# A change to a kernel

A Trainium2 kernel in Tile for eight cores. Each change is traced through the code before it is run; then its result is given, and at the end why.

## The inputs

From the reference program:

~~~python
D_MODEL = 1024
BATCH = 1
SEQ = 256
DEPTH = 2
N_A_LAYERS = DEPTH // 2
N_B_LAYERS = DEPTH - N_A_LAYERS
HEAD_DIM = 64
DIFF_HEADS = D_MODEL // (2 * HEAD_DIM)
MOBA_HEADS = D_MODEL // HEAD_DIM
D_FF = 2816
ROPE_THETA = 10000.0
MOBA_BLOCK = 256
MOBA_TOPK = 3
DIFF_Q_CHUNK = 128
MOBA_Q_CHUNK = 64
FFN_RESIDUAL_SCALE = 0.5
NORM_EPS = 1e-6
kernel_name = "yoco_diffattn_moba_macaron_sandwich"
_drawn_inputs = setup_float32
def setup_float32(seed: int = 0) -> dict:
    key = jax.random.key(0)
    ks = jax.random.split(key, 16)
    f32 = jnp.float32
    nrm = lambda k, shape, s: jax.random.normal(k, shape, f32) * s
    gain = lambda k, shape: 1.0 + 0.05 * jax.random.normal(k, shape, f32)
    return {
        "x": jax.random.normal(ks[0], (BATCH, SEQ, D_MODEL), f32),
        "ffn_norm": gain(ks[1], (DEPTH, 2, 2, D_MODEL)),
        "ffn_w_in": nrm(ks[2], (DEPTH, 2, D_MODEL, 2 * D_FF), D_MODEL ** -0.5),
        "ffn_w_out": nrm(ks[3], (DEPTH, 2, D_FF, D_MODEL), D_FF ** -0.5),
        "mix_norm": gain(ks[4], (DEPTH, 2, D_MODEL)),
        "diff_w_qkv": nrm(ks[5], (N_A_LAYERS, D_MODEL, 3 * D_MODEL), D_MODEL ** -0.5),
        "diff_lambda": nrm(ks[6], (N_A_LAYERS, 4, HEAD_DIM), 0.1),
        "diff_subln": gain(ks[7], (N_A_LAYERS, 2 * HEAD_DIM)),
        "diff_w_o": nrm(ks[8], (N_A_LAYERS, D_MODEL, D_MODEL), D_MODEL ** -0.5),
        "kv_norm": gain(ks[9], (D_MODEL,)),
        "kv_w": nrm(ks[10], (D_MODEL, 2 * D_MODEL), D_MODEL ** -0.5),
        "moba_w_q": nrm(ks[11], (N_B_LAYERS, D_MODEL, D_MODEL), D_MODEL ** -0.5),
        "moba_w_o": nrm(ks[12], (N_B_LAYERS, D_MODEL, D_MODEL), D_MODEL ** -0.5),
    }
def setup_float32(seed=0):
    import zlib
    import numpy as np
    out = dict(_drawn_inputs(seed))
    spreads = {}
    factors = {}
    for name, (base, spread) in spreads.items():
        noise = np.random.default_rng([zlib.crc32(name.encode()), seed]).standard_normal(out[name].shape)
        drawn = base * np.exp(spread * noise) if base else spread * noise
        out[name] = __import__('jax').numpy.asarray(drawn.astype(out[name].dtype))
    for name, factor in factors.items():
        out[name] = (out[name] * factor).astype(out[name].dtype)
    return out
def setup_inputs():
    return {k: jnp.asarray(v).astype(jnp.bfloat16) for k, v in setup_float32(0).items()}
~~~

## The kernel

This version passes the check below. Lines that stand in the diff are not repeated here, as marked.

~~~python
import numpy as np
from contextlib import ExitStack
from concourse import mybir, bass
BF = mybir.dt.bfloat16
F32 = mybir.dt.float32
ALU = mybir.AluOpType
ACT = mybir.ActivationFunctionType
AX = mybir.AxisListType
GROUPS = [list(range(8))]
CORES = ("core_a", "core_b", "hbm")
D = 1024
FF = 352
# ... lines 13 to 18 stand in the diff
        "diff_w_o": (None, CORES, None),
        "moba_w_q": (None, None, CORES),
        "moba_w_o": (None, CORES, None),
    }
def rope_np():
    pos = np.arange(256, dtype=np.float32)
    inv = (1.0 / (10000.0 ** (np.arange(0, 64, 2, dtype=np.float32) / 64))).astype(np.float32)
    ang = pos[:, None] * inv[None, :]
    ang = np.concatenate([ang, ang], -1)
    c, s = np.cos(ang), np.sin(ang)
    s = s.copy()
    s[:, :32] *= -1.0
    t = np.stack([np.stack([c * 0.125, c], 1), np.stack([s * 0.125, s], 1)], 1)
    return np.ascontiguousarray(t.reshape(2, 128, 256).transpose(1, 0, 2).astype(np.float32))
def kernel(tc, ins, outs):
    nc = tc.nc
    v, s, pe, gp = nc.vector, nc.scalar, nc.tensor, nc.gpsimd
    import ml_dtypes
    cst = np.zeros((128, 128 + 256 + 16 + 8), np.float32)
    cst[:, 0:128] = np.eye(128)
    m = np.zeros((128, 256), np.float32)
    i = np.arange(128)
    m[:, 128:] = np.where(i[None, :] <= i[:, None], 0.0, -1e30)
    cst[:, 128:384] = m
    cst[np.arange(128), 384 + np.arange(128) % 16] = 1.0
    cst[:, 400:408] = 1.0
    cst_d = nc.inline_tensor(cst.astype(ml_dtypes.bfloat16), name="cst_tab")
    cf = np.zeros((128, 16 + 128 + 8), np.float32)
    cf[0:16, 0:16] = np.eye(16)
    cf[:, 16:144] = 1.0
    cf[:, 144:147] = np.array([4.0, 2.0, 0.0]) / D
    cf[:, 147:150] = np.array([-0.5, -1.0, 0.0])
    cf_d = nc.inline_tensor(cf, name="cf_tab")
    rope_d = nc.inline_tensor(rope_np(), name="rope_tab")
    with ExitStack() as st:
        W = st.enter_context(tc.sbuf_pool(name="wts", bufs=1))
        K = st.enter_context(tc.sbuf_pool(name="keep", bufs=1))
        T = st.enter_context(tc.sbuf_pool(name="tmp", bufs=2))
# ... lines 57 to 85 stand in the diff
        wqkv = W.tile([128, 8, 3, 128], BF, name="wqkv")
        wo = W.tile([128, D], BF, name="wo")
# ... lines 88 to 127 stand in the diff
        ones = cb[:, 400:401]
        id16 = cfs[0:16, 0:16]
        ones16 = cfs[0:16, 16:144]
        vk = cfs[:, 144:147]
        vp_ = cfs[:, 147:150]
        qz = [[K.tile([128, 2, 128], BF, name=f"qz{a}{g}") for g in range(2)] for a in range(2)]
        kT = K.tile([128, 256], BF, name="kT")
        vv_ = [K.tile([128, 128], BF, name=f"v{g}") for g in range(2)]
        kT2 = K.tile([128, 256], BF, name="kT2")
        vv2 = [K.tile([128, 2, 128], BF, name=f"v2{g}") for g in range(2)]
        for t_ in vv2 + qz[0] + qz[1]:
            gp.memset(t_[:], 0.0)
        def rs3(ss, n, k, name):
            vv = T.tile([n, 2], F32, tag=f"rv{n}", name=name + "v")
            v.scalar_tensor_tensor(out=vv[:, 0:k], in0=ss.to_broadcast([n, k]) if k > 1 else ss, scalar=EPS * D, in1=vk[:n, 0:k], op0=ALU.add, op1=ALU.mult)
            r = T.tile([n, 2], F32, tag=f"rr{n}", name=name + "r")
            gp.tensor_tensor(out=r[:, 0:k], in0=vv[:, 0:k], in1=vp_[:n, 0:k], op=ALU.pow)
            return r
        def rs1(ss, n, scale, name):
            vv = T.tile([n, 1], F32, tag=f"sv{n}", name=name + "v")
            v.tensor_scalar(out=vv[:], in0=ss, scalar1=scale, scalar2=EPS, op0=ALU.mult, op1=ALU.add)
# ... lines 149 to 161 stand in the diff
            ss = T.tile([128, 1], F32, tag="xss", name="xss")
# ... lines 163 to 178 stand in the diff
            s.copy(out=xr[:], in_=tp[:])
            xres[g] = xr
        nlam = K.tile([128, 1], F32, name="nlam")
        def lam():
            lp = K.tile([128, 2, 64], F32, name="lp")
            lv4 = lamv[:].rearrange("p (a b) d -> p a b d", b=2)
            v.tensor_tensor(out=lp[:], in0=lv4[:, :, 0, :], in1=lv4[:, :, 1, :], op=ALU.mult)
            ls = K.tile([128, 2], F32, name="ls")
            v.tensor_reduce(out=ls[:], in_=lp[:], axis=AX.X, op=ALU.add)
# ... lines 188 to 199 stand in the diff
            semi[0] += 1
            inc = cc.remote_dma_broadcast_einops(dst[:], src, remote_sem=sm, **kw)
# ... lines 202 to 278 stand in the diff
                s.copy(out=xs[:, 0:512], in_=tp[:, 0:512])
                v.tensor_copy(xs[:, 512:1024], tp[:, 512:1024])
                bcast(recv_o[g], xs[:], repeat="R p f -> S (R p) f")
                nc.sync.dma_start(out=outs[0][0, g * 128:(g + 1) * 128, :], in_=recv_o[g][:])
# ... lines 283 to 300 stand in the diff
            t2 = T.tile([128, nh, 64], F32, tag=f"t2{nh}", name=name + "2")
            cs, sn = tab
            rc = r[:, 0:1]
            v.scalar_tensor_tensor(out=t1[:], in0=ps, scalar=rc, in1=cs, op0=ALU.mult, op1=ALU.mult)
            for e in range(2):
                o = slice(e * 32, e * 32 + 32)
                i_ = slice(32 - e * 32, 64 - e * 32)
                v.scalar_tensor_tensor(out=t2[:, :, o], in0=ps[:, :, i_], scalar=rc, in1=sn[:, :, o], op0=ALU.mult, op1=ALU.mult)
            v.tensor_tensor(out=out, in0=t1[:], in1=t2[:], op=ALU.add)
        def tab(g, q):
            tb = rope[:, g].rearrange("p (a q d) -> p a q d", a=2, q=2)
# ... lines 312 to 318 stand in the diff
            nm = T.tile([128, 2], F32, tag="nm", name="nm")
            v.tensor_reduce(out=nm[:], in_=sc[:, :, :nk], axis=AX.X, op=ALU.max, negate=True)
            sm = T.tile([128, 2], F32, tag="sm", name="sm")
            pr = T.tile([128, 2, 256], BF, tag="pr", name="pr")
            for h in range(2):
                s.activation(out=pr[:, h, :nk], in_=sc[:, h, :nk], func=ACT.Exp, bias=nm[:, h:h + 1], scale=1.0, accum_out=sm[:, h:h + 1])
            rc = T.tile([128, 2], F32, tag="rc", name="rc")
            v.reciprocal(out=rc[:], in_=sm[:])
            return pr, rc
        def diag(col, name):
            d = T.tile([128, 128], BF, tag="dg", bufs=4, name=name)
            v.tensor_scalar(out=d[:], in0=ident, scalar1=col, scalar2=None, op0=ALU.mult)
            return d
# ... lines 332 to 338 stand in the diff
                    s.activation(out=o, in_=y[:], func=ACT.Copy, scale=1.0 if scale is None else scale)
                elif scale is None:
                    v.tensor_copy(o, y[:])
                else:
                    v.tensor_scalar(out=o, in0=y[:], scalar1=scale, scalar2=None, op0=ALU.mult)
            a2a(recv_a[b][g], ys[:])
        def qz_ev(qT, src):
# ... lines 346 to 352 stand in the diff
            psv = ps[:, 0:256].rearrange("p (h d) -> p h d", d=64)
# ... lines 354 to 425 stand in the diff
            oT = T.tile([128, 128], BF, tag="oT", name="oT2")
            v.tensor_copy(oT[:], op[:])
            yield
            y_out(b, g, oT, wo2, None)
        def post(k, half):
            t = hpost if half else gT
            return t[:, :, k].unsqueeze(2).to_broadcast([128, 8, 16])
        posts = [post(1, True), post(9, False), post(3, True), post(5, True), post(11, False), post(7, True)]
        def main(b, g):
            if b in (0, 2, 3, 5):
                n = {0: 0, 2: 1, 3: 2, 5: 3}[b]
                h = None if b == 0 else recv_h[b - 1][g]
                r = r0[g] if b == 0 else recv_r[b - 1][g]
                yield from ffn(b, n, g, h, r)
            elif b == 1:
                yield from diff(b, g, recv_h[0][g], recv_r[0][g])
# ... lines 442 to 480 stand in the diff
            pass
~~~

## The check

Each version is built for the chip and then run in the instruction-level simulator with its race detector on. The run must end, and the outputs must be finite and agree with the reference within bounds. A version can fail by a data race, a semaphore race, a deadlock, NaN or inf, wrong values, a read of memory that it has not written, or a refusal by the build. The simulator fills memory that was never written with NaN and refuses most reads of bytes that still belong to an earlier tile. Tile gives a tile its slot at its first write; tiles of one tag take their slots in the order in which the code first writes them, while other ready work may be reordered; a deadlock over slots is found when the kernel is built.

## Change 1, to the kernel above

~~~diff
--- before.py
+++ after.py
@@ -13,6 +13,7 @@
 EPS = 1e-6
 LAM_INIT = 0.2
 KS = (128, 128, 96)
+LIM = 3
 def input_shard_spec():
     return {
         "ffn_w_out": (None, None, CORES, None),
@@ -57,29 +58,33 @@
         P = st.enter_context(tc.psum_pool(name="ps", bufs=1))
         def pt(shape, dt, tag, bufs, name):
             return P.tile(shape, dt, tag=tag, bufs=bufs, name=name)
-        def gu(shape, dt, name):
-            return pt(shape, dt, "gu", 4, name)
+        def gu(shape, dt, name, tag="gate"):
+            return pt(shape, dt, tag, 2 if tag in ("y", "st") else 1, name)
         recv_a = [[K.tile([128, D], BF, name=f"ra{b}_{g}") for g in range(2)] for b in range(6)]
         recv_h = [[K.tile([128, 128, 8], BF, name=f"rh{b}_{g}") for g in range(2)] for b in range(5)]
         recv_r = [[K.tile([128, 1 if b in (0, 3) else 2], F32, name=f"rr{b}_{g}") for g in range(2)] for b in range(5)]
         recv_o = [K.tile([128, D], BF, name=f"ro{g}") for g in range(2)]
         allrecv = [t[:] for q in (recv_a, recv_h, recv_r) for r in q for t in r] + [t[:] for t in recv_o]
+        warm = K.tile([128, 256], BF, name="warm")
+        v.memset(warm[:], 0.0)
+        tw = K.tile([128, 1], F32, name="tw")
+        s.activation(out=tw[:], in_=warm[:, 0:1], func=ACT.Tanh)
+        def dummy(n):
+            t = gu([128, 256], F32, "dum", "y")
+            for _ in range(n):
+                pe.matmul(t[:], lhsT=warm[:, 0:128], rhs=warm[:], start=True, stop=True)
         xt = [K.tile([128, D], BF, name=f"xt{g}") for g in range(2)]
         for g in range(2):
             nc.sync.dma_start(out=xt[g][:], in_=ins["x"][0, g * 128:(g + 1) * 128, :])
         cb = K.tile([128, 408], BF, name="cb")
         nc.scalar.dma_start(out=cb[:], in_=cst_d[:, :])
-        gr = K.tile([14, D], BF, name="gr")
-        v.memset(gr[:], 0.0)
-        nc.scalar.dma_start(out=gr[0:8, :], in_=ins["ffn_norm"].rearrange("a b c d -> (a b c) d"))
+        ga = K.tile([8, D], BF, name="ga")
+        nc.scalar.dma_start(out=ga[:], in_=ins["ffn_norm"].rearrange("a b c d -> (a b c) d"))
         pid = nc.partition_id()
         cc = st.enter_context(tc.collective(replica_groups=GROUPS, shared_outs=allrecv, sems=34))
         sems = list(cc.sems)
         cfs = K.tile([128, 152], F32, name="cfs")
         nc.scalar.dma_start(out=cfs[:], in_=cf_d[:, :])
-        nc.scalar.dma_start(out=gr[8:12, :], in_=ins["mix_norm"].rearrange("a b d -> (a b) d"))
-        nc.scalar.dma_start(out=gr[12:13, :], in_=ins["kv_norm"].rearrange("(a d) -> a d", a=1))
-        nc.scalar.dma_start(out=gr[13:14, 0:128], in_=ins["diff_subln"][:, :])
         xo = [K.tile([16, D], BF, name=f"xo{g}") for g in range(2)]
         w_in = [W.tile([128, 8, 2, FF], BF, name=f"w_in{n}") for n in range(4)]
         w_out = [W.tile([128, 3, D], BF, name=f"w_out{n}") for n in range(4)]
@@ -88,40 +93,50 @@
         wkv = W.tile([128, 8, 2, 128], BF, name="wkv")
         wq2 = W.tile([128, 8, 128], BF, name="wq2")
         wo2 = W.tile([128, D], BF, name="wo2")
-        def load_in(n):
+        loads = []
+        def ld(out, in_, lim):
+            i_ = nc.sync.dma_start(out=out, in_=in_)
+            if lim:
+                tc.add_manual_dep(i_.ins, loads[-lim].ins.name, mybir.DependencyInfo(mybir.DependencyClass.Sync, mybir.DependencyReason.DATA))
+            loads.append(i_)
+        def load_in(n, lim, step=1):
             src = ins["ffn_w_in"][n // 2, n % 2].rearrange("(c p) (u f) -> p c u f", p=128, u=2)
-            for c in range(8):
-                nc.sync.dma_start(out=w_in[n][:, c], in_=src[:, c, :, bass.ds(pid * FF, FF)])
-        def load_out(n):
+            for c in range(0, 8, step):
+                ld(w_in[n][:, c:c + step], src[:, c:c + step, :, bass.ds(pid * FF, FF)], lim)
+        def load_out(n, lim):
             src = ins["ffn_w_out"][n // 2, n % 2]
             for k, kk in enumerate(KS):
-                nc.sync.dma_start(out=w_out[n][:kk, k, :], in_=src[k * 128:k * 128 + kk, :])
-        load_in(0)
+                ld(w_out[n][:kk, k, :], src[k * 128:k * 128 + kk, :], lim)
+        def load_qkv(dst, src, nu, lim):
+            src = src.rearrange("(c p) (u f) -> p c u f", p=128, u=nu)
+            for u in range(nu):
+                for h in range(2):
+                    ld(dst[:, h * 4:h * 4 + 4, u, :], src[:, h * 4:h * 4 + 4, u, bass.ds(pid * 128, 128)], lim)
+        load_in(0, 0)
+        load_out(0, 0)
+        gb = K.tile([6, D], BF, name="gb")
+        v.memset(gb[:], 0.0)
         for g in range(2):
             nc.scalar.dma_start(out=xo[g][:], in_=ins["x"][0, bass.ds(pid * 16 + g * 128, 16), :])
+        nc.scalar.dma_start(out=gb[0:4, :], in_=ins["mix_norm"].rearrange("a b d -> (a b) d"))
+        nc.scalar.dma_start(out=gb[4:5, :], in_=ins["kv_norm"].rearrange("(a d) -> a d", a=1))
+        nc.scalar.dma_start(out=gb[5:6, 0:128], in_=ins["diff_subln"][:, :])
         rope = K.tile([128, 2, 256], F32, name="rope")
         nc.scalar.dma_start(out=rope[:], in_=rope_d[:, :, :])
         lamv = K.tile([128, 4, 64], BF, name="lamv")
         nc.scalar.dma_start(out=lamv[:], in_=ins["diff_lambda"][0].rearrange("a d -> (a d)").partition_broadcast(128).rearrange("p (a d) -> p a d", a=4))
-        load_out(0)
-        qsrc = ins["diff_w_qkv"][0].rearrange("(c p) (u f) -> p c u f", p=128, u=3)
-        for u in range(3):
-            for h in range(2):
-                nc.sync.dma_start(out=wqkv[:, h * 4:h * 4 + 4, u, :], in_=qsrc[:, h * 4:h * 4 + 4, u, bass.ds(pid * 128, 128)])
-        nc.sync.dma_start(out=wo[:], in_=ins["diff_w_o"][0])
-        load_in(1)
-        load_out(1)
-        load_in(2)
-        load_out(2)
-        ksrc = ins["kv_w"].rearrange("(c p) (u f) -> p c u f", p=128, u=2)
-        for u in range(2):
-            for h in range(2):
-                nc.sync.dma_start(out=wkv[:, h * 4:h * 4 + 4, u, :], in_=ksrc[:, h * 4:h * 4 + 4, u, bass.ds(pid * 128, 128)])
+        load_qkv(wqkv, ins["diff_w_qkv"][0], 3, LIM)
+        ld(wo[:], ins["diff_w_o"][0], LIM)
+        load_in(1, LIM)
+        load_out(1, LIM)
+        load_in(2, LIM)
+        load_out(2, LIM)
+        load_qkv(wkv, ins["kv_w"], 2, LIM)
         for h in range(2):
-            nc.sync.dma_start(out=wq2[:, h * 4:h * 4 + 4, :], in_=ins["moba_w_q"][0].rearrange("(c p) f -> p c f", p=128)[:, h * 4:h * 4 + 4, :])
-        nc.sync.dma_start(out=wo2[:], in_=ins["moba_w_o"][0])
-        load_in(3)
-        load_out(3)
+            ld(wq2[:, h * 4:h * 4 + 4, :], ins["moba_w_q"][0].rearrange("(c p) f -> p c f", p=128)[:, h * 4:h * 4 + 4, :], LIM)
+        ld(wo2[:], ins["moba_w_o"][0], LIM)
+        load_in(3, LIM)
+        load_out(3, LIM)
         ident = cb[:, 0:128]
         mask = cb[:, 128:384]
         sel = cb[:, 384:400]
@@ -149,13 +164,16 @@
             r = T.tile([n, 1], F32, tag=f"sr{n}", name=name + "r")
             gp.tensor_tensor(out=r[:], in0=vv[:], in1=vp_[:n, 0:1], op=ALU.pow)
             return r
-        gT_ps = pt([128, 8, 16], BF, "r", 2, "gT_ps")
-        for c in range(8):
-            pe.transpose(gT_ps[:, c, 0:14], gr[:, c * 128:(c + 1) * 128], ident[:14, :14])
         gT = K.tile([128, 8, 16], F32, name="gT")
-        v.tensor_copy(gT[:, :, 0:14], gT_ps[:, :, 0:14])
         hpost = K.tile([128, 8, 16], F32, name="hpost")
-        v.tensor_scalar(out=hpost[:, :, 0:14], in0=gT[:, :, 0:14], scalar1=0.5, scalar2=None, op0=ALU.mult)
+        def gains(src, n, off):
+            ps = gu([128, 8, 8], BF, "gT_ps", "st")
+            for c in range(8):
+                pe.transpose(ps[:, c, 0:n], src[:, c * 128:(c + 1) * 128], ident[:n, :n])
+            v.tensor_copy(gT[:, :, off:off + n], ps[:, :, 0:n])
+        def gains2():
+            gains(gb, 6, 8)
+            v.tensor_scalar(out=hpost[:, :, 0:8], in0=gT[:, :, 0:8], scalar1=0.5, scalar2=None, op0=ALU.mult)
         xres = [None, None]
         h0, r0 = [], []
         def start(g):
@@ -163,16 +181,18 @@
             junk = T.tile([128, D], BF, tag="junk", name="junk")
             s.activation(out=junk[:], in_=xt[g][:], func=ACT.Square, accum_out=ss[:])
             h = K.tile([128, 8, 128], BF, name=f"h0_{g}")
-            tp = gu([128, 8, 128], BF, "tp")
+            tp = gu([128, 8, 128], BF, "tp", ("yT", "hp")[g])
             for c in range(8):
                 pe.transpose(tp[:, c, :], xt[g][:, c * 128:(c + 1) * 128], ident)
+            if g == 0:
+                gains(ga, 8, 0)
             for hf in range(2):
                 sl = slice(hf * 4, hf * 4 + 4)
                 v.tensor_tensor(out=h[:, sl], in0=tp[:, sl], in1=gT[:, sl, 0].unsqueeze(2).to_broadcast([128, 4, 128]), op=ALU.mult)
             h0.append(h)
             r0.append(rs3(ss[:], 128, 2, "x0"))
         def own(g):
-            tp = pt([128, 8, 16], BF, "r", 2, "tpo")
+            tp = gu([128, 8, 16], BF, "tpo", "st")
             for c in range(8):
                 pe.transpose(tp[:, c, :], xo[g][:, c * 128:(c + 1) * 128], ident[:16, :16])
             xr = T.tile([128, 8, 16], F32, tag=f"xres{g}", name="xr0")
@@ -188,12 +208,9 @@
             le = K.tile([128, 2], F32, name="le")
             s.activation(out=le[:], in_=ls[:], func=ACT.Exp)
             v.tensor_scalar(out=nlam[:], in0=le[:, 1:2], scalar1=le[:, 0:1], scalar2=-LAM_INIT, op0=ALU.subtract, op1=ALU.add)
-        def fold(wt, k, x=1.0):
-            for c in range(8):
+        def fold(wt, k, cs, x=1.0):
+            for c in cs:
                 v.tensor_scalar(out=wt[:, c], in0=wt[:, c], scalar1=gT[:, c, k:k + 1], scalar2=x, op0=ALU.mult, op1=ALU.mult)
-        def fold_diff():
-            fold(wqkv, 8, 2.0)
-            v.tensor_scalar(out=wo[:], in0=wo[:], scalar1=gT[:, 0, 13:14], scalar2=1.0 - LAM_INIT, op0=ALU.mult, op1=ALU.mult)
         semi = [0]
         def bcast(dst, src, **kw):
             sm = sems[semi[0]]
@@ -202,77 +219,87 @@
             cc.wait_inc(sm, inc, acquire=[dst[:]])
         def a2a(dst, src):
             bcast(dst, src, rearrange="R (S p) f -> S (R p) f")
+        def inproj(n, ts, hvs, u, cs):
+            for c in cs:
+                for t, hv in zip(ts, hvs):
+                    pe.matmul(t[:, :FF], lhsT=hv(c), rhs=w_in[n][:, c, u, :], start=(c == 0), stop=(c == 7))
+        pre0 = {}
+        def first():
+            tags = (("gate", "up"), ("y", "y"))
+            for g in range(2):
+                pre0[g] = [gu([128, 512], F32, "i0", tags[g][u]) for u in range(2)]
+            for c in range(8):
+                for g in range(2):
+                    for u in range(2):
+                        pe.matmul(pre0[g][u][:, :FF], lhsT=h0[g][:, c, :], rhs=w_in[0][:, c, u, :], start=(c == 0), stop=(c == 7))
         def ffn(b, n, g, h, r):
-            def hv(c):
-                return h0[g][:, c, :] if b == 0 else h[:, :, c]
-            gt = gu([128, 512], F32, "gate")
-            up = gu([128, 512], F32, "up")
             if b == 0:
-                for c in range(8):
-                    for u, t in ((0, gt), (1, up)):
-                        pe.matmul(t[:, :FF], lhsT=hv(c), rhs=w_in[n][:, c, u, :], start=(c == 0), stop=(c == 7))
+                gt, up = pre0[g]
             else:
-                for u, t in ((0, gt), (1, up)):
-                    for c in range(8):
-                        pe.matmul(t[:, :FF], lhsT=hv(c), rhs=w_in[n][:, c, u, :], start=(c == 0), stop=(c == 7))
+                gt = gu([128, 512], F32, "gate", "gate")
+                up = gu([128, 512], F32, "up", "up")
+                def mm(t, u, cs):
+                    for c in cs:
+                        pe.matmul(t[:, :FF], lhsT=h[:, :, c], rhs=w_in[n][:, c, u, :], start=(c == 0), stop=(c == 7))
+                mm(gt, 0, range(8))
             th = T.tile([128, FF], F32, tag="th", name="th")
             s.activation(out=th[:], in_=gt[:, :FF], func=ACT.Tanh, scale=r[:, 0:1])
             uu = T.tile([128, FF], F32, tag="uu", name="uu")
             v.scalar_tensor_tensor(out=uu[:], in0=th[:], scalar=1.0, in1=gt[:, :FF], op0=ALU.add, op1=ALU.mult)
+            yield
+            if b:
+                mm(up, 1, range(4))
+            yield
+            if b:
+                mm(up, 1, range(4, 8))
             hid = T.tile([128, FF], BF, tag="hid", name="hid")
-            for lo, hi in ((0, 128), (128, FF)):
-                v.scalar_tensor_tensor(out=hid[:, lo:hi], in0=uu[:, lo:hi], scalar=r[:, 1:2], in1=up[:, lo:hi], op0=ALU.mult, op1=ALU.mult)
-            yield
-            hp = pt([128, 3, 128], BF, "y", 2, "hp")
-            hT = T.tile([128, 3, 128], BF, tag="hT", name="hT")
-            for k, kk in enumerate(KS):
-                pe.transpose(hp[:kk, k, :], hid[:, k * 128:k * 128 + kk], ident)
-                if k == 0:
-                    s.copy(out=hT[:, 0, :], in_=hp[:, 0, :])
-            s.copy(out=hT[:, 1, :], in_=hp[:, 1, :])
-            v.tensor_copy(hT[:96, 2, :], hp[:96, 2, :])
+            v.scalar_tensor_tensor(out=hid[:], in0=uu[:], scalar=r[:, 1:2], in1=up[:, :FF], op0=ALU.mult, op1=ALU.mult)
+            hp = gu([128, 2, 128], BF, "hp", "hp")
+            hp2 = gu([96, 128], BF, "hp2", "st")
+            hT = T.tile([128, 2, 128], BF, tag="hT", name="hT")
+            hT2 = T.tile([96, 128], BF, tag="hT2", name="hT2")
+            for k in range(2):
+                pe.transpose(hp[:, k, :], hid[:, k * 128:k * 128 + 128], ident)
+            pe.transpose(hp2[:], hid[:, 256:352], ident)
+            s.copy(out=hT[:], in_=hp[:])
+            v.tensor_copy(hT2[:], hp2[:])
             yield
             ys = T.tile([128, D], BF, tag="ys", name="ys")
             for j in range(2):
-                y = pt([128, 512], F32, "y", 2, "y")
+                y = gu([128, 512], F32, "y", "y")
                 for k, kk in enumerate(KS):
-                    pe.matmul(y[:], lhsT=hT[:kk, k, :], rhs=w_out[n][:kk, k, j * 512:(j + 1) * 512], start=(k == 0), stop=(k == 2))
+                    pe.matmul(y[:], lhsT=hT[:, k, :] if k < 2 else hT2[:], rhs=w_out[n][:kk, k, j * 512:(j + 1) * 512], start=(k == 0), stop=(k == 2))
                 if j == 0:
                     s.copy(out=ys[:, 0:512], in_=y[:])
+                    yield
                 else:
                     v.tensor_copy(ys[:, 512:1024], y[:])
             a2a(recv_a[b][g], ys[:])
         def chain(b, g, post):
-            cp = pt([128, 512], F32, "r", 2, "cp")
-            yT = cp[:, 0:128].rearrange("p (c t) -> p c t", c=8)
-            ssp = cp[0:16, 128:129]
-            rb = cp[:, 144:160]
-            ss2 = cp[0:16, 176:177]
+            yT = gu([128, 8, 16], F32, "yT", "yT")
             ra = recv_a[b][g]
             for c in range(8):
                 pe.matmul(yT[:, c, :], lhsT=ra[:, c * 128:(c + 1) * 128], rhs=sel, start=True, stop=True)
             sq = T.tile([128, 8, 16], BF, tag="sq", name="sq")
-            s.activation(out=sq[:], in_=yT, func=ACT.Square)
+            s.activation(out=sq[:], in_=yT[:], func=ACT.Square)
             yg = T.tile([128, 8, 16], F32, tag="yg", name="yg")
-            v.tensor_tensor(out=yg[:], in0=yT, in1=post, op=ALU.mult)
-            for c in range(8):
-                pe.matmul(ssp, lhsT=sq[:, c, :], rhs=ones, start=(c == 0), stop=(c == 7))
-            def dummy(n):
-                for _ in range(n):
-                    pe.matmul(cp[:, 256:512], lhsT=ident, rhs=mask, start=True, stop=True)
-            yield
-            r = rs1(ssp, 16, 1.0 / D, "po")
-            dummy(6)
+            v.tensor_tensor(out=yg[:], in0=yT[:], in1=post, op=ALU.mult)
+            yield
+            ssp = gu([16, 1], F32, "ssp", "st")
+            for c in range(8):
+                pe.matmul(ssp[:], lhsT=sq[:, c, :], rhs=ones, start=(c == 0), stop=(c == 7))
+            r = rs1(ssp[:], 16, 1.0 / D, "po")
+            yield
             dg = T.tile([16, 16], F32, tag="dg16", name="dg16")
             v.tensor_scalar(out=dg[:], in0=id16, scalar1=r[:, 0:1], scalar2=None, op0=ALU.mult)
-            pe.matmul(rb, lhsT=ones16, rhs=dg[:], start=True, stop=True)
+            rb = gu([128, 16], F32, "rb", "st")
+            pe.matmul(rb[:], lhsT=ones16, rhs=dg[:], start=True, stop=True)
             t = T.tile([128, 8, 16], F32, tag="ct", name="ct")
-            v.tensor_tensor(out=t[:], in0=yg[:], in1=rb.unsqueeze(1).to_broadcast([128, 8, 16]), op=ALU.mult)
-            dummy(2)
+            v.tensor_tensor(out=t[:], in0=yg[:], in1=rb[:].unsqueeze(1).to_broadcast([128, 8, 16]), op=ALU.mult)
             if b == 5:
                 xf = T.tile([128, 8, 16], BF, tag="xf", name="xf")
                 v.tensor_tensor(out=xf[:], in0=t[:], in1=xres[g][:], op=ALU.add)
-                tp = pt([16, D], BF, "y", 2, "tpf")
+                tp = gu([16, D], BF, "tpf", "y")
                 for c in range(8):
                     pe.transpose(tp[:, c * 128:(c + 1) * 128], xf[:, c, :], ident)
                 xs = T.tile([16, D], BF, tag="xs", name="xs")
@@ -283,18 +310,18 @@
                 return
             hb = T.tile([128, 16, 8], BF, tag="hb", name="hb")
             v.tensor_tensor(out=hb[:].rearrange("p t c -> p c t"), in0=t[:], in1=xres[g][:], op=ALU.add)
-            bcast(recv_h[b][g], hb[:].rearrange("p t c -> p (t c)"), repeat="R p (t c) -> S p (R t) c", c=8) if False else bcast(
-                recv_h[b][g][:].rearrange("p (r t) c -> p r (t c)", r=8), hb[:].rearrange("p t c -> p (t c)"), repeat="R p f -> S p R f")
+            bcast(recv_h[b][g][:].rearrange("p (r t) c -> p r (t c)", r=8), hb[:].rearrange("p t c -> p (t c)"), repeat="R p f -> S p R f")
             yield
             sq2 = T.tile([128, 16, 8], BF, tag="sq2", name="sq2")
             s.activation(out=sq2[:], in_=hb[:], func=ACT.Square)
             xn = T.tile([128, 8, 16], F32, tag=f"xres{g}", name="xn")
             v.tensor_tensor(out=xn[:], in0=t[:], in1=xres[g][:], op=ALU.add)
             xres[g] = xn
-            for c in range(8):
-                pe.matmul(ss2, lhsT=sq2[:, :, c], rhs=ones, start=(c == 0), stop=(c == 7))
+            ss2 = gu([16, 1], F32, "ss2", "st")
+            for c in range(8):
+                pe.matmul(ss2[:], lhsT=sq2[:, :, c], rhs=ones, start=(c == 0), stop=(c == 7))
             k = 1 if b in (0, 3) else 2
-            r3 = rs3(ss2, 16, k, "pr")
+            r3 = rs3(ss2[:], 16, k, "pr")
             bcast(recv_r[b][g], r3[:, 0:k], repeat="R p f -> S (R p) f")
         def rope_ev(ps, tab, nh, r, out, name):
             t1 = T.tile([128, nh, 64], F32, tag=f"t1{nh}", name=name + "1")
@@ -312,7 +339,7 @@
             return [tb[:, a, q, :].unsqueeze(1).to_broadcast([128, 2, 64]) for a in range(2)]
         def softmax(g, qT, kT):
             nk = 128 * (g + 1)
-            sc = gu([128, 2, 256], F32, "sc")
+            sc = gu([128, 2, 256], F32, "sc", "gate")
             for h in range(2):
                 pe.matmul(sc[:, h, :nk], lhsT=ident, rhs=mask[:, 256 - nk:256], start=True, stop=False)
                 pe.matmul(sc[:, h, :nk], lhsT=qT[:, h, :], rhs=kT[:, :nk], start=False, stop=True)
@@ -332,7 +359,7 @@
         def y_out(b, g, oT, wt, scale):
             ys = T.tile([128, D], BF, tag="ys", name="ysa")
             for j in range(2):
-                y = pt([128, 512], F32, "y", 2, "ya")
+                y = gu([128, 512], F32, "ya", "y")
                 pe.matmul(y[:], lhsT=oT[:], rhs=wt[:, j * 512:(j + 1) * 512], start=True, stop=True)
                 o = ys[:, j * 512:(j + 1) * 512]
                 if j == 0:
@@ -346,7 +373,7 @@
             s.copy(out=qT[0:64, 0, :], in_=src[0:64])
             v.tensor_copy(qT[64:128, 1, :], src[64:128])
         def diff(b, g, h, r):
-            ps = gu([128, 384], F32, "qkv")
+            ps = gu([128, 384], F32, "qkv", "gate")
             for c in range(8):
                 pe.matmul(ps[:], lhsT=h[:, :, c], rhs=wqkv[:, c].rearrange("p u f -> p (u f)"), start=(c == 0), stop=(c == 7))
             qk = T.tile([128, 4, 64], BF, tag="qk", name="qk")
@@ -354,72 +381,78 @@
             for q in (1, 0):
                 rope_ev(psv[:, 2 * q:2 * q + 2], tab(g, q), 2, r, qk[:, 2 * q:2 * q + 2, :], f"rd{q}")
             s.activation(out=vv_[g][:], in_=ps[:, 256:384], func=ACT.Copy, scale=r[:, 0:1])
-            yield
-            tq = gu([128, 2, 128], BF, "tq")
+            dummy(4)
+            yield
+            tk = gu([128, 128], BF, "tk", "hp")
+            tq = gu([128, 128], BF, "tq", "up")
             qkf = qk[:].rearrange("p h d -> p (h d)")
-            for q in (1, 0):
-                pe.transpose(tq[:, q, :], qkf[:, q * 128:(q + 1) * 128], ident)
+            pe.transpose(tk[:], qkf[:, 128:256], ident)
+            pe.transpose(tq[:], qkf[:, 0:128], ident)
             qT = qz[0][g]
-            s.copy(out=kT[:, g * 128:(g + 1) * 128], in_=tq[:, 1, :])
-            qz_ev(qT, tq[:, 0, :])
+            s.copy(out=kT[:, g * 128:(g + 1) * 128], in_=tk[:])
+            qz_ev(qT, tq)
             yield
             pr, rc = softmax(g, qT, kT)
             rl = T.tile([128, 1], F32, tag="rl", name="rl")
             v.tensor_tensor(out=rl[:], in0=rc[:, 1:2], in1=nlam[:], op=ALU.mult)
             d1 = diag(rc[:, 0:1], "d1")
             d2 = diag(rl[:, 0:1], "d2")
-            yield
-            at_ps = gu([128, 2, 128], F32, "atp")
+            dummy(4)
+            yield
+            at_ps = gu([128, 2, 128], F32, "atp", "hp")
             for kb in range(g + 1):
                 pe.matmul(at_ps[:, kb, :], lhsT=pr[:, 0, kb * 128:(kb + 1) * 128], rhs=d1[:], start=True, stop=False)
                 pe.matmul(at_ps[:, kb, :], lhsT=pr[:, 1, kb * 128:(kb + 1) * 128], rhs=d2[:], start=False, stop=True)
             at = T.tile([128, 2, 128], BF, tag="at", name="at")
             s.copy(out=at[:, :g + 1], in_=at_ps[:, :g + 1])
-            op = gu([128, 256], F32, "op")
+            op = gu([128, 128], F32, "op", "up")
             for kb in range(g + 1):
-                pe.matmul(op[:, 0:128], lhsT=vv_[kb][:], rhs=at[:, kb, :], start=(kb == 0), stop=(kb == g))
+                pe.matmul(op[:], lhsT=vv_[kb][:], rhs=at[:, kb, :], start=(kb == 0), stop=(kb == g))
             osq = T.tile([128, 128], BF, tag="osq", name="osq")
-            s.activation(out=osq[:], in_=op[:, 0:128], func=ACT.Square)
+            s.activation(out=osq[:], in_=op[:], func=ACT.Square)
             oT = T.tile([128, 128], BF, tag="oT", name="oT")
-            v.tensor_copy(oT[:], op[:, 0:128])
-            pe.matmul(op[:, 128:129], lhsT=osq[:], rhs=ones, start=True, stop=True)
-            rs = rs1(op[:, 128:129], 128, 1.0 / 128, "su")
+            v.tensor_copy(oT[:], op[:])
+            oss = gu([128, 1], F32, "oss", "gate")
+            pe.matmul(oss[:], lhsT=osq[:], rhs=ones, start=True, stop=True)
+            rs = rs1(oss[:], 128, 1.0 / 128, "su")
             yield
             y_out(b, g, oT, wo, rs[:, 0:1])
         def kvproj(g, h, r):
-            ps = gu([128, 256], F32, "kps")
+            ps = gu([128, 256], F32, "kps", "hp")
             for c in range(8):
                 pe.matmul(ps[:], lhsT=h[:, :, c], rhs=wkv[:, c].rearrange("p u f -> p (u f)"), start=(c == 0), stop=(c == 7))
             kk = T.tile([128, 2, 64], BF, tag="kk", name="kk")
             rope_ev(ps[:, 0:128].rearrange("p (h d) -> p h d", d=64), tab(g, 1), 2, r, kk[:], "rk")
             for hh in range(2):
                 s.activation(out=vv2[g][:, hh, hh * 64:hh * 64 + 64], in_=ps[:, 128 + hh * 64:192 + hh * 64], func=ACT.Copy, scale=r[:, 0:1])
-            tq = gu([128, 128], BF, "tk")
+            tq = gu([128, 128], BF, "tk2", "hp")
             pe.transpose(tq[:], kk[:].rearrange("p h d -> p (h d)"), ident)
             s.copy(out=kT2[:, g * 128:(g + 1) * 128], in_=tq[:])
         def moba(b, g, h, r):
-            ps = gu([128, 128], F32, "qps")
+            ps = gu([128, 128], F32, "qps", "gate")
             for c in range(8):
                 pe.matmul(ps[:], lhsT=h[:, :, c], rhs=wq2[:, c, :], start=(c == 0), stop=(c == 7))
             qk = T.tile([128, 2, 64], BF, tag="kk", name="qq")
             rope_ev(ps[:].rearrange("p (h d) -> p h d", d=64), tab(g, 0), 2, r, qk[:], "rq")
-            yield
-            tq = gu([128, 128], BF, "tq2")
+            dummy(6)
+            yield
+            tq = gu([128, 128], BF, "tq2", "up")
             pe.transpose(tq[:], qk[:].rearrange("p h d -> p (h d)"), ident)
             qT = qz[1][g]
             qz_ev(qT, tq)
             yield
             pr, rc = softmax(g, qT, kT2)
             dg = [diag(rc[:, hh:hh + 1], f"dd{hh}") for hh in range(2)]
-            yield
-            at_ps = gu([128, 2, 2, 128], F32, "atp2")
+            dummy(4)
+            yield
+            at_ps = gu([128, 2, 2, 128], F32, "atp2", "hp")
             for hh in range(2):
                 for kb in range(g + 1):
                     pe.matmul(at_ps[:, hh, kb, :], lhsT=pr[:, hh, kb * 128:(kb + 1) * 128], rhs=dg[hh][:], start=True, stop=True)
             at = T.tile([128, 2, 2, 128], BF, tag="at2", name="at2")
             s.copy(out=at[:, 0, :g + 1], in_=at_ps[:, 0, :g + 1])
             v.tensor_copy(at[:, 1, :g + 1], at_ps[:, 1, :g + 1])
-            op = gu([128, 128], F32, "op2")
+            op = gu([128, 128], F32, "op2", "up")
             for hh in range(2):
                 for kb in range(g + 1):
                     pe.matmul(op[:], lhsT=vv2[kb][:, hh, :], rhs=at[:, hh, kb, :], start=(hh == 0 and kb == 0), stop=(hh == 1 and kb == g))
@@ -442,39 +475,56 @@
             else:
                 yield from moba(b, g, recv_h[3][g], recv_r[3][g])
         def after(b, g):
-            if b == 0 and g == 0:
-                own(0)
-                own(1)
-                lam()
-                fold_diff()
-            elif b == 0 and g == 1:
-                fold(w_in[1].rearrange("p c u f -> p c (u f)"), 2)
-            elif b == 1 and g == 0:
-                pass
-            elif b == 1 and g == 1:
-                fold(w_in[2].rearrange("p c u f -> p c (u f)"), 4)
-                fold(wkv.rearrange("p c u f -> p c (u f)"), 12, 2.0)
-            elif b == 2 and g == 1:
-                fold(wq2, 10, 2.0)
-            elif b == 3 and g == 0:
-                fold(w_in[3].rearrange("p c u f -> p c (u f)"), 6)
-            if b == 3:
+            cs = range(4 * g, 4 * g + 4)
+            if b == 0:
+                if g == 0:
+                    own(0)
+                    own(1)
+                    gains2()
+                fold(wqkv, 8, cs, 2.0)
+                if g == 1:
+                    lam()
+                    v.tensor_scalar(out=wo[:], in0=wo[:], scalar1=gT[:, 0, 13:14], scalar2=1.0 - LAM_INIT, op0=ALU.mult, op1=ALU.mult)
+            elif b == 1:
+                fold(w_in[1].rearrange("p c u f -> p c (u f)"), 2, cs)
+            elif b == 2:
+                fold(w_in[2].rearrange("p c u f -> p c (u f)"), 4, cs)
+                fold(wkv.rearrange("p c u f -> p c (u f)"), 12, cs, 2.0)
+            elif b == 3:
                 kvproj(g, recv_h[2][g], recv_r[2][g])
+                fold(wq2, 10, cs, 2.0)
+            elif b == 4:
+                fold(w_in[3].rearrange("p c u f -> p c (u f)"), 6, cs)
         E = mybir.EngineType
         st.enter_context(tc.manual_schedule(engines={E.PE, E.DVE, E.Activation, E.Pool}))
+        dummy(16)
         for g in range(2):
             start(g)
-        prev = None
-        for b in range(6):
+        first()
+        FFN_ORD = "mcmcmcmcm"
+        ATT_ORD = "mccmcmcmm"
+        m0, m1 = main(0, 0), main(0, 1)
+        for q in (m0, m1):
+            for _ in range(3):
+                next(q)
+        for _ in m0:
+            pass
+        after(0, 0)
+        prev = chain(0, 0, posts[0])
+        for q in (m1, prev, m1, prev):
+            next(q, None)
+        for _ in prev:
+            pass
+        after(0, 1)
+        prev = chain(0, 1, posts[0])
+        for b in range(1, 6):
             for g in range(2):
-                m = main(b, g)
-                parts = [m, prev] if prev is not None else [m]
-                while parts:
-                    for q in list(parts):
-                        try:
-                            next(q)
-                        except StopIteration:
-                            parts.remove(q)
+                gens = {"m": main(b, g), "c": prev}
+                for q in FFN_ORD if b in (0, 2, 3, 5) else ATT_ORD:
+                    next(gens[q], None)
+                for q in "cm":
+                    for _ in gens[q]:
+                        pass
                 after(b, g)
                 prev = chain(b, g, posts[b])
         for _ in prev:
~~~

### Trace

1. Hunks in diff order.
- `LIM = 3`.
- `gu` gets tags: `gate`, `up`, `yT`, `hp` with one buffer, `y` and `st` with two. `warm`, `tw` and `dummy` are new; `gr` becomes `ga` [8,D] and `gb` [6,D].
- Loads go through `ld`, with manual dependencies three loads back.
- Gains are split into `gains` and `gains2`; `start` and `own` change tags; `fold` takes a chunk range.
- `first` computes block 0's projections into `pre0`; `ffn` has five segments; hT splits into hT and hT2.
- `chain` splits `cp` into `yT`, `ssp`, `rb`, `ss2`; `diff`, `kvproj`, `moba` get tags, and `diff` and `moba` get dummies.
- `after` folds by halves; the driver uses fixed orders.

2. PSUM space. 1+1+1+1+2+2 = 8 buffers, each padded to one 2 KiB bank, and the old `gu` 4, `r` 2, `y` 2 tags are gone from the printed calls. Largest tiles: `tp` [128,8,128] bf16 = 2048 B, `tpf` [16,1024] bf16 = 2048 B, `sc` [128,2,256] fp32 = 2048 B. The sum is exactly the eight banks that the Trainium skill's PSUM page gives.

3. Gains. `ga` rows 0..7 are ffn_norm; `gb` rows 0..3 mix_norm, 4 kv_norm, 5 subln, the remainder zeroed by `v.memset(gb[:], 0.0)` before the row DMAs. `gains(ga, 8, 0)` fills gT columns 0..7 and `gains(gb, 6, 8)` fills 8..13, the indices the folds use (8, 10, 11, 12, 13). The transposes have even runs 8 and 6 at byte offsets 16c, so the paired two-byte writes land aligned. Is hpost read past column 7? `posts` asks it for 1, 3, 5, 7 only. Is it written first? `gains2()` runs in `after(0, 0)`, before chain(0,0)'s first `next`. The views in `posts` are built earlier but nothing reads through them until then.

4. `start`. g=0 takes `yT`, then `gains` takes `st` and writes gT, then h0 reads gT column 0. g=1 takes `hp`. Every read of both tiles is inside `start`, ahead of their next users.

5. `first`. `dummy(16)` takes y tile 1; `pre0[1]` takes y tiles 2 and 3, the latter reusing tile 1's slot after its matmuls. `pre0[0]` takes gate and up. Four groups interleave over c, each in its own bank, with start at c=0 and stop at c=7; no group clears another's bits. Does anything ask for `y` before `pre0[1]` is consumed? m0's three `next` calls reach the yield after hT: th, uu, hid, hp, hp2, with no y. m1's three then read both y tiles into th, uu and hid. Only after that does `for _ in m0` write a y tile. No later holder of that tag is pending, so the two slots are enough.

6. One-buffer tags under the interleave. The hazard is a tile read after the next tile of its tag is first written, which can be a cycle in the fixed engine order.
- `gate`: gt is read by th and uu in its own segment; qkv by rope and vv_; sc by the max and Exp; oss by rs1, all before a yield.
- `up`: written in segments 2 and 3, read by hid in segment 3. It spans yields, but chain and the dummies never use that tag, and one main is live at a time after block 0. In diff, tq is read by qz_ev before op is written.
- `hp`: hp, tk, atp and atp2 are copied in the segment that writes them; kps is fully read by rope and the V copies before `tk2` is written.
- `yT`: read by sq and yg before chain's first yield.
No cycle forms on these four.

7. Two-buffer tags. `st`: ssp, rb, ss2, hp2, tpo and gains are each written and read within one segment. `y`: ffn's j=0 tile is copied before its yield; dummy tiles have no reader, so their only accessors are the earlier matmuls on PE; tpf is copied before its bcast. Both are clean.

8. Segment counts. ffn has 4 yields, so 5 segments; `"mcmcmcmcm"` gives 5 m and 4 c. chain has 4 segments for b<5. diff and moba have 5, and `"mccmcmcmm"` gives 5 m, 4 c. Leftovers are drained, and `next(..., None)` tolerates the end.

9. Order of messages. First trip: m0 sends recv_a[0][0] before chain(0,0) reads it; m1's fifth `next` sends recv_a[0][1]; chain(0,0) drains before main(1,0) reads recv_h[0][0] and recv_r[0][0]. Middle: chain(2,1) drains inside (3,0), and chain(2,0) inside (2,1), so kvproj in `after(3, g)` reads complete recv_h[2][g]. Last: main(5,1) drains chain(5,0), then the final loop drains chain(5,1). A chain's matmuls wait on sends already issued on every core in the same order, which leaves no circular wait. The semaphore count is 12+10+10+2 = 34, as declared.

10. Folds by halves. wqkv: `after(0,0)` chunks 0..3, `after(0,1)` 4..7, used in main(1,0). w_in[1] in after(1,·) for b=2; w_in[2] and wkv in after(2,·) for b=3 and kvproj; wq2 in after(3,·) for b=4; w_in[3] in after(4,·) for b=5. Each chunk is scaled once, before its first use. `lam` and the wo scaling occur in after(0,1), ahead of diff.

11. FFN operands. hid [128,352] is transposed in 128, 128, 96: hp [128,2,128] and hp2 [96,128]. The output matmul pairs hT[:, k, :] with 128 rows and hT2 with `w_out[n][:96, 2]`; partition counts agree. Up's accumulation runs c 0..3 then 4..7 in one bank, start only at c=0, and nothing else writes that bank. The Vector instructions added or altered have at most one tensor from PSUM: hid has uu plus up, t has yg plus rb.

12. Loads. The 11 loads of block 0 have lim 0, so `loads[-3]` exists when LIM begins, and each edge points to an earlier DMA. These DMAs fill single-buffer weight tiles not used before, so they wait on no compute. Read as "the first argument depends on the named one", the edges form a forward chain. The documented call carries a `reason=` and NoSync; whether this form with Sync and no reason is accepted is not shown. That remains a builder risk rather than a found fault.

13. dummy: warm is zeroed by `v.memset(warm[:], 0.0)` before the tanh and every matmul; results are finite and unread. Later dummies in diff and moba write y only with each earlier y tile already copied or, if it is a dummy tile, without a reader. T tags hold: r0's two tiles fill `rr128`, which nothing else in the printed code uses, and chain's `sr16` is separate from diff's `sr128`.

14. Weighing. No fault found. The riskiest new access is `pre0[1]` holding both y slots across m0's early segments; it is closed by the loop `for _ in range(3): next(q)` running m1 through hid before `for _ in m0`. The residual doubt is the manual dependency call. The forecast is a pass.

Verdict before the run: it passes the check (chance of passing: 83 in 100).

### Result

The version passed the check.

## Why change 1 passed

A near version deadlocked:

~~~text
concourse.bass_interp.DeadlockException: Deadlock detected!
Tile y_386 (needed by I-387, InstMatmult from kernel.py::271) is waiting for a slot of tag 'y' (without tag= or offset=, a tile's tag is its name) of pool 'ps' (bufs=2); all of that tag's slots are held by i0_336, i0_337.
If the tiles on a line above must be live at the same time, raise bufs= for their tag or give some of them another tag.
Core 0, ins I-388, InstMatmult from kernel.py::271 deadlocked waiting for instruction I-387, InstMatmult from kernel.py::271 to start in instruction I-388
[cut]
~~~

From that version to this one:

~~~diff
--- before.py
+++ after.py
@@ -504,6 +504,19 @@
         FFN_ORD = "mcmcmcmcm"
         ATT_ORD = "mccmcmcmm"
-        prev = iter(())
-        for b in range(6):
+        m0, m1 = main(0, 0), main(0, 1)
+        for q in (m0, m1):
+            for _ in range(3):
+                next(q)
+        for _ in m0:
+            pass
+        after(0, 0)
+        prev = chain(0, 0, posts[0])
+        for q in (m1, prev, m1, prev):
+            next(q, None)
+        for _ in prev:
+            pass
+        after(0, 1)
+        prev = chain(0, 1, posts[0])
+        for b in range(1, 6):
             for g in range(2):
                 gens = {"m": main(b, g), "c": prev}
~~~

The tightest spot is tag `y`, which has two slots. `tags = (("gate", "up"), ("y", "y"))` makes `first()` put both projection tiles of `pre0[1]` there. Their last readers are `th`, `uu` and `hid` of `main(0, 1)`, while `main(0, 0)` needs a `y` tile for its output matmul.

In this version `for _ in range(3): next(q)` runs for both `m0` and `m1`. Three resumptions carry `ffn` through `hid` to the yield after `hT2`, before any `y` allocation. Both `pre0[1]` tiles are therefore fully read in code order before `for _ in m0` writes the first output tile, and two slots suffice.

The near version used `prev = iter(())` and `for b in range(6)`. `main(0, 0)` ran all five segments before `main(0, 1)` started, so its `y` matmul stood ahead of the reads that would free the slots. The message names this: `y_386` (I-387) waits, and the slots are held by `i0_336, i0_337`; that these are `pre0[1]` follows from the name `i0` and the tag.

The rule, from the message and the stated slot behaviour: when all slots of its tag are held, a tile cannot be first written until one is released, and the release waits for the old tile's readers. That deadlock arises while building, so no program reaches a chip.

The trace in hindsight. The forecast was right. Step 5 decided it: it counted the two `y` slots, saw `pre0[1]` take both, and followed three `next` calls on each generator to `hid` before `for _ in m0`. Recounted and correct: 8 PSUM banks, 11 unthrottled loads, 5 segments in `ffn`, `diff` and `moba`, 4 in `chain` for b below 5, and 12+10+10+2 = 34 semaphores. At least three details are wrong, and none changes the verdict. Step 3 lists column 11 among the indices that the folds use: the folds and the `wo` scaling read 8, 10, 12 and 13 of the `gb` columns, while 9 and 11 are read through `posts`. Step 2 says that the old `y` tag is gone, but `gu(..., "y")` still uses it with two buffers, and the sum counts it once. Step 6 describes `gate` and `up` as later blocks fill them; in block 0 `first()` writes both, and `main(0, 0)` reads them before any other tile of those tags is written. Step 12 left open whether `tc.add_manual_dep` takes `Sync` with no `reason=`; the pass settles that the builder accepts it. No body had to be assumed: each line range left out of the listing, those in `bcast` and `main` included, stands in the diff.

To carry over. When a change computes tiles early into a tag that the consuming stage also allocates from, count the tag's slots and check that, in the fixed emission order, every reader of an early tile comes before the stage's first write under that tag that needs its slot.
